# A change to a kernel

A Trainium2 kernel in raw Bass. Each change is traced through the code before it is run; then its result is given, and at the end why.

## The inputs

From the reference program:

~~~python
D_MODEL = 1024
BATCH = 1
SEQ = 512
DEPTH = 1
NSA_HEADS = 8
NSA_KV_GROUPS = 2
NSA_HPG = NSA_HEADS // NSA_KV_GROUPS
NSA_HEAD_DIM = 64
CMP_BLOCK = 32
CMP_STRIDE = 16
CMP_HIDDEN = 256
SLC_BLOCK = 64
SLC_COUNT = 16
WINDOW = 512
Q_BLOCK = 128
ROPE_THETA = 500000.0
ROPE_DIM = NSA_HEAD_DIM // 4
RET_HEADS = 4
RET_HEAD_DIM = 128
RET_CHUNK = 128
RET_ROT_BASE = 10000.0
MLP_HIDDEN = 4 * D_MODEL
NORM_EPS = 1e-6
NEG = -1e30
BIG = 1e30
NSA_Q_W = NSA_HEADS * NSA_HEAD_DIM
NSA_KV_W = NSA_KV_GROUPS * NSA_HEAD_DIM
RET_W = RET_HEADS * RET_HEAD_DIM
IN_SIZES = (NSA_Q_W, NSA_KV_W, NSA_KV_W, NSA_KV_W, NSA_KV_W, NSA_KV_W, NSA_KV_W, 3 * NSA_HEADS,
            RET_W, RET_W, RET_W, RET_W, D_MODEL, D_MODEL)
IN_WIDTH = sum(IN_SIZES)
CHUNK = 64
HEAD_DIM = 64
FOX_HEADS = 8
DSA_HEADS = 8
IDX_HEADS = 8
IDX_DIM = 32
TOPK_MAX = 256
ROPE_FRACTION = 4
D_FF = 2816
N_SUBLAYERS = 3
FOX_WIDTH = FOX_HEADS * HEAD_DIM
DSA_WIDTH = DSA_HEADS * HEAD_DIM
D_IN = sum(IN_SIZES_2)
def setup_inputs(seed=0):
    out = dict(first_inputs(seed))
    for name, value in second_inputs(seed + 1).items():
        if name != "x":
            out[name + "_2"] = value
    return out
def setup_inputs(seed=0):
    import zlib
    import numpy as np
    out = dict(_drawn_inputs(seed))
    spreads = {}
    factors = {'norm_mix': 3.777,
     'cmp_pos_k': 8.0,
     'cmp_pos_v': 3.876,
     'norm_mlp': 3.072,
     'norm_final': 2.802,
     'ada_b_2': 3.493,
     'norm_g_2': 4.241,
     'fox_f_bias_2': 64.0,
     'fox_qk_g_2': 8.0,
     'dsa_qk_g_2': 8.0}
    for name, (base, spread) in spreads.items():
        noise = np.random.default_rng([zlib.crc32(name.encode()), seed]).standard_normal(out[name].shape)
        drawn = base * np.exp(spread * noise) if base else spread * noise
        out[name] = jnp.asarray(drawn.astype(out[name].dtype))
    for name, factor in factors.items():
        out[name] = (out[name] * factor).astype(out[name].dtype)
    return out
~~~

## The kernel

This version passes the check below. Parts that the changes do not touch are left out, as marked.

~~~python
import math
from contextlib import ExitStack
import numpy as np
import concourse.bass as bass
from concourse import mybir
F32 = mybir.dt.float32
F32R = mybir.dt.float32r
I32 = mybir.dt.int32
ALU = mybir.AluOpType
ACT = mybir.ActivationFunctionType
AX = mybir.AxisListType.X
P = 128
# ... lines 13 to 18 left out
ADA_SLOTS = 2
# ... lines 20 to 39 left out
def weight_stream():
    at, n = {}, 0
    for name, count in (("nsa", 10), ("rq", 4), ("cmpk", 4), ("rk", 4), ("cmpv", 4), ("rvg", 8), ("mixb1", 12), ("mixa1", 12), ("out1", 8),
                        ("up0", 16), ("down0", 16), ("up1", 16), ("down1", 16),
# ... lines 44 to 70 left out
def plan_projection(blocks):
    chunks, per_block = [], []
    for n, b in enumerate(blocks):
        mine = []
        if b[0] in "BK":
            for c in b[4]:
                if c[0] in ("rope", "norm", "normrope"):
                    mine.append(len(chunks))
                    chunks.append(c)
        per_block.append(mine)
    turns = []
    for n in range(len(blocks) + 2):
        now = []
        if 0 <= n - 2 < len(blocks):
            now += [("perm", v) for v in per_block[n - 2] if chunks[v][0] == "normrope"]
        if 0 <= n - 1 < len(blocks):
            now += [("perm" if chunks[v][0] == "rope" else "ms", v) for v in per_block[n - 1]]
        turns.append(now)
    return chunks, turns
def mix_kernel(nc, T, out):
    with ExitStack() as ctx:
# ... lines 92 to 195 left out
        def ada_slot(u):
            return trig[:, u % ADA_SLOTS, :, :].rearrange("p a n -> p (a n)")
# ... lines 198 to 210 left out
        x_turned, x_ready = sem("x_turned"), sem("x_ready")
        vec_turned, vec_ready, vec_scaled = sem("vec_turned"), sem("vec_ready"), sem("vec_scaled")
        cond_sig, cond_ready = sem("cond_sig"), sem("cond_ready")
        ada_landed = [sem(f"ada_landed{i}") for i in range(ADA_SLOTS)]
        mod_added, mod_turned, mod_summed = (sem(n) for n in ("mod_added", "mod_turned", "mod_summed"))
# ... lines 216 to 218 left out
        gf_sq, root_ready, dn_scaled = sem("gf_sq"), sem("root_ready"), sem("dn_scaled")
# ... lines 220 to 233 left out
        up_mm, up_relu, up_t, up_hi, up_ready = (sem(n) for n in ("up_mm", "up_relu", "up_t", "up_hi", "up_ready"))
# ... lines 235 to 238 left out
        PLAN = {name: plan_projection(b) for name, b in BL.items()}
# ... lines 240 to 251 left out
        for name in BL:
            p = P0[name]
            for turn in PLAN[name][1]:
                for kind, v in turn:
# ... lines 256 to 266 left out
        for name in BL:
            for turn in PLAN[name][1]:
                for kind, v in turn:
# ... lines 270 to 290 left out
        TAIL = dict(out1=2, down1=3, f1down1=2, out2=2)
        X_BEFORE_DOWN = dict(out1=8, down0=16, down1=24, f1down0=40, f1down1=48, out2=56, f2down0=64, f2down1=72)
# ... lines 293 to 296 left out
        DOWN_K = dict(down0=16, down1=16, f1down0=12, f1down1=10, f2down0=12, f2down1=10, out1=8, out2=8)
        for d, name in enumerate(X_BEFORE_DOWN):
# ... lines 299 to 307 left out
        UNITS2 += [("dsa", i, cc) for i in range(NT) for cc in range(2)]
        BLOCKS2 = [i + 1 for _, i, _ in UNITS2]
        TURNS2 = [sum(BLOCKS2[:u]) for u in range(len(UNITS2) + 1)]
        FILL2 = [0] * 6 + [1, 2, 3, 4, 6, 8, 10, 13, 16, 19, 22, 24, 24]
        N_SELECT = 2 + 2 * (TOPK // 8)
        SELECTED = [0, 0, 4, 12, 20, 27, 34, 40, 46, 57, 68, 78, 88, 96, 102, 102, 102, 102, 102]
        at_qk, at_max, at_exp, at_nrm, at_tr, at_pt, at_pv, at_hi, at_done = (
            {ph: sem(f"{ph}_{w}") for ph in ("nsa", "fd")} for w in ("qk", "max", "exp", "nrm", "tr", "pt", "pv", "hi", "done"))
        mb_g, mb_p, mb_sig, mb_m = (sem(n) for n in ("mb_g", "mb_p", "mb_sig", "mb_m"))
        ma_g, ma_p, ma_sig, ma_m, ma_t, ma_hi = (sem(n) for n in ("ma_g", "ma_p", "ma_sig", "ma_m", "ma_t", "ma_hi"))
        masks_ready = sem("masks_ready")
        BRANCH = [(0, 0), (0, 1), (1, 0), (1, 1), (0, 2), (1, 2), (2, 0), (2, 1), (2, 2), (3, 0), (3, 1), (3, 2)]
        def branch_done(done, name, n, c, step):
            return (done, n + (5 if name[-1] == "2" else 1)) if c == 0 else (w_used, AT[name] + BRANCH.index((n, step)) + 1)
        def branch_gate(name, n, c):
# ... lines 323 to 331 stand in the diff
        for i, hs in UNITS:
            SUMS.append(SUMS[-1] + len(hs))
        ONES = col(C_AV + 1)
        def by_group(t, slot, c):
            return t[:, slot, :].rearrange("p (k g c d) -> p c k g d", k=4, g=2, c=2)[:, c]
        def by_head(t, slot, c):
            return t[:, slot, :].rearrange("p (k c g d) -> p c k g d", k=4, g=2, c=2)[:, c]
        block = ctx.enter_context(nc.Block())
        @block.sync
        def _(sp):
            def load(s, src, after=None):
                slot = AT_SLOT(s)
                if s == 1:
                    for t in range(NT):
                        sp.wait_ge(ld_x[t], 16)
# ... lines 347 to 367 left out
            def load_projection(name, w, start=0, end=N_SLABS):
                s = AT[name]
                for b in BL[name]:
# ... lines 371 to 375 left out
                    elif b[0] == "K":
# ... lines 377 to 443 left out
            load_rows("out1", T["w_out"][0], 0)
# ... lines 445 to 496 left out
        def _(pe):
            after_compress = {"rk": 1, "rvg": 2}
            def three(out_, lhi, llo, rhi, rlo, first, last):
                pe.matmul(out_, lhi, rhi, start=first, stop=False)
# ... lines 501 to 505 left out
            def turn_vectors():
                pe.wait_ge(ld_rows, 16 * N_ROW_DMAS)
                pe.wait_ge(x_ready, KD)
# ... lines 509 to 528 left out
            def idle(n, count):
                s = AT[{3: "f1up0", 4: "fox", 5: "f2up0"}[n]]
                pe.wait_ge(w_split, s + 1)
                pe.wait_ge(x_ready, X_BEFORE_NORM[n] + 2)
# ... lines 533 to 535 left out
            def token_sums(src, bank, first, last):
                for t in range(NT):
                    mm = pe.matmul(ps[:, bank, t:t + 1], src[:, t * P:t * P + P], cst[:, C_MEAN:C_MEAN + 1],
                                   start=first and t == 0, stop=last, skip_group_check=True)
# ... lines 540 to 545 left out
            def late_sum(e):
                pe.wait_ge(lt_add, 7 * (e + 1))
                token_sums(LATE[e][7], 6, True, True).then_inc(lt_sum, 1)
            def late_spread(e):
                pe.wait_ge(lt_rcp, e + 1)
                spread(1 + e, 7).then_inc(lt_all, 1)
            def projection(name, hn):
                chunks, turns = PLAN[name]
# ... lines 554 to 563 left out
                for n in range(len(blocks) + 2):
                    if n < len(blocks):
# ... lines 566 to 587 left out
                        elif b[0] == "A":
# ... lines 589 to 603 left out
                        elif b[0] == "G":
# ... lines 605 to 639 left out
                    for kind, v in turns[n]:
                        c = chunks[v]
# ... lines 642 to 694 left out
            def compress_out():
# ... lines 696 to 699 left out
                    for hc in range(2):
                        at = (2 * kv + hc) * 64
                        mm = pe.transpose(ps[:, 7, at:at + 62], hidrow[0:62, kv, P * hc:P * hc + P], cst[0:62, C_ID:C_ID + 62])
                mm.then_inc(cm_turn, 1)
                pe.wait_ge(cm_hidT, 1)
                for kv in range(2):
                    for g in range(2):
                        gs = slice(64 * g, 64 * g + 64)
                        for hc in range(2):
                            hid = hidc[:, kv, hc, N_CMP * g:N_CMP * (g + 1)]
                            if kv == 0:
                                mm = pe.matmul(ps[gs, 7, 0:N_CMP], cmpw2[:, 0, hc, :], hid, start=hc == 0, stop=hc == 1)
                            else:
                                mm = pe.matmul(ps[0:N_CMP, 7, 128 + 64 * g:192 + 64 * g], hid, cmpw2[:, 1, hc, :],
                                               start=hc == 0, stop=hc == 1)
# ... lines 715 to 721 stand in the diff
                    mm = pe.transpose(ps[:, 4 + m // 4, (m % 4) * P:(m % 4 + 1) * P], modsum(b)[:, m * P:(m + 1) * P], ident)
                mm.then_inc(mod_turned, 1)
            def index_unit(u):
                i, heads = UNITS[u]
                if u >= 1:
                    pe.wait_ge(ix_relu, u)
                n = (i + 1) * P
                for a, h in enumerate(heads):
                    rs = slice(32 * (h % 4), 32 * (h % 4) + 32)
                    mm = pe.matmul(ps[:, 6 + a % 2, a // 2 * n:a // 2 * n + n], iqT[rs, h // 4, i * P:(i + 1) * P],
                                   ikT[rs, 0, 0:n], start=True, stop=True)
                mm.then_inc(ix_mm, 1)
            def branch(name, d, k0, k1, outs, outs_ready):
                (n, step), c = BRANCH[d // 2], d % 2
                s, before = AT[name] + d // 2, 8 if name[-1] == "2" else 0
                if k0 == 0:
# ... lines 738 to 741 left out
                    elif (n, step) in ((1, 0), (0, 2)):
                        pe.wait_ge(mb_sig, before + (1 if step == 0 else 3) + c)
                    elif step == 0 and n >= 2 or (n, step) == (1, 2):
                        pe.wait_ge(mb_m, before + 2 * (n - 1) + c + 1)
                    elif step == 2:
# ... lines 747 to 755 left out
                if k1 == 4 and k1 > k0:
                    if c == 1:
                        mm.then_inc(w_used, 1)
                    elif step > 0:
                        mm.then_inc((mb_g, mb_p)[step - 1], 1)
            def nsa_attention():
# ... lines 762 to 771 left out
                def turn(u, j):
                    t, nk = TURNS1[u] + j, min(P, WIDTH1[u])
                    if j == 0:
                        pe.wait_ge(at_nrm["nsa"], u + 1)
                        if u == 0:
                            pe.wait_ge(rt_root, 4)
                    if t >= 2:
                        pe.wait_ge(at_pt["nsa"], t - 1)
                    for p in range(2):
                        for g in range(2):
                            mm = pe.transpose(ps[0:nk, 3 + t % 2, (2 * g + p) * P:(2 * g + p + 1) * P],
                                              P3[u % 3][:, 2 * p + g, j * P:j * P + nk], ident)
                    mm.then_inc(at_tr["nsa"], 1)
# ... lines 785 to 800 left out
                for r in range(n + 2):
# ... lines 802 to 805 left out
                    for j in range(nb + 1):
# ... lines 807 to 812 left out
                        if j < nb:
                            turn(r - 2, j)
# ... lines 815 to 859 left out
            def fd_attention():
# ... lines 861 to 880 left out
                def turn(u, j):
                    t = TURNS2[u] + j
                    if j == 0:
                        pe.wait_ge(at_nrm["fd"], u + 1)
                    if t >= 2:
                        pe.wait_ge(at_pt["fd"], t - 1)
                    for p in range(2):
                        for g in range(2):
                            mm = pe.transpose(ps[:, 3 + t % 2, (2 * g + p) * P:(2 * g + p + 1) * P],
                                              P3[u % 3][:, 2 * p + g, j * P:j * P + P], ident)
                    mm.then_inc(at_tr["fd"], 1)
# ... lines 892 to 914 left out
                for r in range(n + 2):
# ... lines 916 to 921 left out
                    for j in range(nb + 1):
# ... lines 923 to 927 left out
                        if j < nb:
                            turn(r - 2, j)
# ... lines 930 to 976 left out
            def up(h):
                s0, u0 = AT[f"up{h}"], 16 * h
                def blocks(i, first=False, before=()):
                    for b in range(2):
                        for q in range(2):
# ... lines 982 to 986 left out
                            for x in range(8):
                                opening = first and h == 0 and b == 0
                                c, k = (x % 2, x // 2) if opening else (x // 4, x % 4)
                                ch, kk = 2 * b + c, 4 * q + k
                                if kk == 0:
                                    if first:
                                        if h == 1:
                                            pe.wait_ge(x_ready, X_BEFORE_DOWN["down0"] + ch + 1)
                                    else:
                                        pe.wait_ge(up_relu, i * 4 + (u0 + ch - 3))
                                if opening and c == 0:
                                    pe.wait_ge(h_ready, 8 + kk + 1)
                                mm = three(ps[:, ch, :], hi[:, k, P * c:P * c + P], lo[:, k, P * c:P * c + P],
                                           hhi[:, kk, :], hlo[:, kk, :], kk == 0, kk == 7)
                                if kk == 7 and c == 0:
# ... lines 1002 to 1009 stand in the diff
                s0, u0 = AT[f"f{f + 1}up{h}"], 22 * f + 12 * h
                n = 6 - h
                x_before = X_BEFORE_DOWN[f"f{f + 1}down0"]
                def blocks(i, first=False, before=()):
                    for w, done, free in ((0, ff_g, ff_m1), (1, ff_u, ff_m2)):
                        for q in range(2):
                            j = 2 * w + q
                            if j in before:
                                before[j]()
                            pe.wait_ge(w_split, i * 4 + (s0 + j + 1))
                            hi, lo = slab(s0 + j)
                            for x in range(8):
                                opening = first and h == 0 and w == 0
                                c, k = (x % 2, x // 2) if opening else (x // 4, x % 4)
                                kk = 4 * q + k
                                if kk == 0:
                                    if first:
                                        if h == 1:
                                            pe.wait_ge(x_ready, x_before + 2 * w + c + 1)
                                    else:
                                        pe.wait_ge(free, i * 2 + (u0 + c - 1))
                                if opening and c == 0:
                                    pe.wait_ge(h_ready, 8 * hn + kk + 1)
                                mm = three(ps[:, 2 * w + c, :], hi[:, k, P * c:P * c + P], lo[:, k, P * c:P * c + P],
                                           hhi[:, kk, :], hlo[:, kk, :], kk == 0, kk == 7)
                                if kk == 7 and c == 0:
                                    mm.then_inc(done, 1)
# ... lines 1037 to 1044 stand in the diff
                blocks(0, True)
                with pe.Fori(1, n) as i:
                    blocks(i)
            def ffn(f, hn):
                for h in range(2):
                    name = f"f{f + 1}down{h}"
                    ffn_up(f, h, hn)
                    u1 = 22 * f + 12 * h + (12 if h == 0 else 10)
                    def free(m):
                        if m < 4:
                            pe.wait_ge((ff_m1, ff_m2)[m // 2], u1)
                        elif f == 0 and h == 0:
                            pe.wait_ge(mod_summed, 9)
                            if m >= 6:
                                pe.wait_ge(root_ready, 2)
                        elif h == 1:
                            pe.wait_ge(x_ready, X_BEFORE_DOWN[f"f{f + 1}down0"] + m + 1)
# ... lines 1062 to 1070 left out
            pe.wait_ge(vec_ready, 2)
            pe.wait_ge(ld_rest, 16)
            projection("nsa", 0)
            projection("rq", 0)
            compress_hidden(0)
            projection("rk", 0)
            compress_hidden(1)
            projection("rvg", 0)
            compress_out()
            retention()
            pe.wait_ge(cm_done, 3)
            pe.wait_ge(cond_ready, 1)
            pe.wait_ge(rt_sd, 16)
            nsa_attention()
            mix_last("mixa1", O1["a"], (at_done["nsa"], NT))
            down("out1", mixhi1, mixlo1, mx_ready, 0,
# ... lines 1087 to 1096 stand in the diff
            norm(4)
            projection("fox", 3)
            projection("dsa", 3)
            forget_keys()
            fd_attention()
            mix_last("mixb2", O2["b"], (at_done["fd"], 2 * NT))
            down("out2", mixhi2, mixlo2, mx_ready, 8,
                 lambda m: pe.wait_ge(ma_m if m < 2 else ma_sig, 16) if m in (0, 1, 6, 7) else None)
            norm(5)
            ffn(1, 4)
            for t in range(NT):
                for m in range(KD):
                    if t == 0:
                        pe.wait_ge(x_ready, 73 + m)
                    mm = pe.transpose(ps[:, 2 * t + m // 4, (m % 4) * P:(m % 4 + 1) * P], xT[:, m, t * P:t * P + P], ident)
# ... lines 1112 to 1114 left out
        def _(sc):
# ... lines 1116 to 1139 left out
            def norm(n, late=()):
                if n == 0:
# ... lines 1142 to 1151 left out
                    for m in (7, 6, 5, 4):
                        sc.wait_ge(x_turned, KD - m)
                        sc.activation(xT[:, m, :], ps[:, m, :], ACT.Copy).then_inc(x_ready, 1)
# ... lines 1155 to 1163 left out
                else:
                    e = STAT[n]
                    sc.activation(early[:, n + 2:n + 3], col(C_EPS), ACT.Sqrt)
                    for m in range(KD):
                        sc.wait_ge(x_ready, X_BEFORE_NORM[n] + m + 1)
# ... lines 1169 to 1185 left out
            def plain_highs(n, late):
                for m in range(KD):
                    sc.wait_ge(x_ready, X_BEFORE_NORM[n] + m + 1)
# ... lines 1189 to 1194 left out
            def projection(name, hooks={}):
                chunks, turns = PLAN[name]
# ... lines 1197 to 1199 left out
                for n in range(len(BL[name]) + 2):
                    if n in hooks:
                        hooks[n]()
                    if n < len(BL[name]):
# ... lines 1204 to 1215 left out
                        for c in (b[4] if b[0] in "BK" else ()):
# ... lines 1217 to 1220 left out
                            elif c[0] == "silu":
# ... lines 1222 to 1256 left out
                    for kind, _ in turns[n]:
# ... lines 1258 to 1394 left out
                                exponentials(r, 1)
                        if j < nb:
                            copy_turned(r - 2, j)
                    filled(r)
                outputs(7)
            def forget():
                z, e = score[0:8, 0, :], score[0:8, 1, :]
                sc.wait_ge(pj_ev, GEND["fox"])
                sc.activation(z, narrowT[0:8, :], ACT.Identity, bias=foxb[:, 0:1]).then_inc(f_z, 1)
                sc.wait_ge(f_e, 1)
                sc.activation(e, e, ACT.Exp, scale=-1.0).then_inc(f_l, 1)
                sc.wait_ge(f_e, 2)
                sc.activation(e, e, ACT.Ln).then_inc(f_l, 1)
            def forget_keys():
                sc.wait_ge(f_copied, 1)
# ... lines 1410 to 1416 stand in the diff
                    else:
                        sc.wait_ge(w_used, AT[f"up{h}"] + n + 1)
                    sc.activation(st[:, n % 4, :], ps[:, n % 4, :], ACT.Relu).then_inc(up_relu, 1)
                    if n >= 1:
                        load_modulation(unit, unit + counts[n - 1])
                        unit += counts[n - 1]
                    if h == 0 and 1 <= n <= 4:
                        late_squares(0, 2 * n - 2, 2 * n)
                    if h == 0 and n == 14:
                        sc.wait_ge(lt_all, 1)
                        sc.activation(rstd[:, :], ps[:, 7, :], ACT.Copy).then_inc(root_ready, 1)
                    sc.wait_ge(up_t, u0 + n + 1)
                    sc.activation(hidhi[:, n, :], tmp[:, n % 4, :], ACT.Copy).then_inc(up_hi, 1)
                    if n % 2:
                        for q in range(2):
                            high(AT[f"up{h}"] + SLOTS + n - 1 + q)
            def highs_and_modulation(name, unit, end, late=0):
                K, s0 = DOWN_K[name], AT[name] + SLOTS
                for k in range(K):
                    load_modulation(unit + k, min(unit + k + 1, end))
                    if k < K - late:
                        high(s0 + k)
            def ffn_up(f, h):
                u0 = 22 * f + 12 * h
                def chunks(i, units=(0, 0)):
                    at = lambda c, k: i * 2 + (u0 + c + k)
                    for c in range(2):
                        if c == 0:
                            sc.wait_ge(ff_g, i + (11 * f + 6 * h + 1))
                        else:
                            sc.wait_ge(w_used, i * 4 + (AT[f"f{f + 1}up{h}"] + 2))
                        sc.activation(st[:, c, :], ps[:, c, :], ACT.Sigmoid).then_inc(ff_sig, 1)
                    load_modulation(*units)
                    for q in range(2):
                        high(AT[f"f{f + 1}up{h}"] + SLOTS + q + 4 * i) if isinstance(i, int) else \
                            high(AT[f"f{f + 1}up{h}"] + SLOTS + q, i)
                    for c in range(2):
                        sc.wait_ge(ff_m2, at(c, 1))
                        o = hidhi[:, 2 * i + c, :] if isinstance(i, int) else hidhi[:, bass.ds(i * 2 + c, 1), :].rearrange(
                            "p k n -> p (k n)")
                        sc.activation(o, tmp[:, 2 + c, :], ACT.Copy).then_inc(ff_hi, 1)
                    for q in range(2, 4):
                        high(AT[f"f{f + 1}up{h}"] + SLOTS + q + 4 * i) if isinstance(i, int) else \
# ... lines 1460 to 1468 stand in the diff
                            sc.wait_ge(lt_sum, 2)
                            sc.activation(root[:, 2, :], ps[:, 6, 0:NT], ACT.Sqrt, bias=col(C_EPS)).then_inc(lt_root, 1)
                        elif i == 5:
                            sc.wait_ge(lt_all, 2)
                            sc.activation(rstd[:, :], ps[:, 7, :], ACT.Copy).then_inc(root_ready, 1)
                    return
                chunks(0)
                with sc.Fori(1, 6 - h) as i:
                    chunks(i)
            def small_weights(count, parts):
                for lo, src in parts:
                    sc.dma_start(wsm[:, :, lo:lo + src.shape[2]], src).then_inc(ld_wsm, 16)
            sc.dma_start(cst[:, 0:C_HD128], T["consts"][:, 0:C_HD128]).then_inc(ld_cst, 16)
            for t in range(NT):
                sc.dma_start(xrow[:, t, :], T["x"][0, t * P:(t + 1) * P, :]).then_inc(ld_x[t], 16)
            with nc.allow_non_contiguous_dma(reason="9 narrow columns"):
                sc.dma_start(cst[:, C_MISC:C_END], T["consts"][:, C_MISC:C_END]).then_inc(ld_misc, 16)
            vectors = [(V_MIX, T["norm_mix"][0]), (V_MLP, T["norm_mlp"][0]), (V_FINAL, T["norm_final"]),
                       (V_G2, T["norm_g_2"][0].rearrange("s d -> (s d)")), (V_C, T["c_2"][0]), (V_ADAB, T["ada_b_2"][0])]
            for at, v in vectors:
                n = v.shape[0] // P
                sc.dma_start(rows[at:at + n, 0:P], v.rearrange("(r p) -> r p", p=P)).then_inc(ld_rows, 16)
            for at, v in ((V2_PEK, T["cmp_pos_k"][0]), (V2_PEV, T["cmp_pos_v"][0])):
# ... lines 1492 to 1507 left out
            def load_modulation(start, end):
                for u in range(start, end):
                    b, k = u // KD, u % KD
                    if u >= ADA_SLOTS:
                        sc.wait_ge(mod_added, u - ADA_SLOTS + 1)
                    sc.dma_start(ada_slot(u), ada[k * P:(k + 1) * P, b * D:(b + 1) * D])\
                      .then_inc(ada_landed[u % ADA_SLOTS], 16)
# ... lines 1515 to 1529 left out
            sc.wait_ge(cm_blk, 1)
            shift_dmas(1)
            compress_sigmoids(0)
            projection("rk")
            compress_sigmoids(1)
            sc.dma_start(dmat[:, :, :], T["decay"].rearrange("p (h n) -> p h n", h=4)).then_inc(ld_dmat, 16)
            projection("rvg")
            retention()
            nsa_attention()
            sc.wait_ge(wsm_ready, 1)
            win2 = T["w_in_2"][0].rearrange("(k p) n -> p k n", p=P)
            sc.wait_ge(pj_ev, GEND["nsa"])
            with nc.allow_non_contiguous_dma(reason="48 narrow columns"):
                small_weights(2, [(0, win2[:, :, W2["ff"]:W2["ff"] + 8]), (8, win2[:, :, W2["ik"]:W2["ik"] + 40])])
            mix_last("mixa1", mixhi1)
            load_modulation(0, ADA_SLOTS)
# ... lines 1546 to 1554 stand in the diff
            sc.dma_start(posi[:, :], T["positions_2"].broadcast_to([P, S])).then_inc(ld_pos, 16)
            highs_of_rows("f1down0")
            for tb in range(2):
                sines((tb, 1))
            ffn_up(0, 1)
            highs_of_rows("f1down1", 2)
            norm(4, [AT["f1down1"] + DOWN_K["f1down1"] - k + SLOTS for k in range(TAIL["f1down1"], 0, -1)])
            projection("fox")
            projection("dsa", {1: forget})
            forget_keys()
            fd_attention()
            mix_last("mixb2", mixhi2)
            highs_of_rows("out2", 2)
            norm(5, [AT["out2"] + DOWN_K["out2"] - k + SLOTS for k in range(TAIL["out2"], 0, -1)])
            ffn_up(1, 0)
            highs_of_rows("f2down0")
# ... lines 1571 to 1578 left out
        def _(v_):
# ... lines 1580 to 1585 left out
            def copy_x(chunks):
                for m in chunks:
                    ve.wait_ge(x_turned, KD - m)
                    ve.tensor_copy(xT[:, m, :], ps[:, m, :]).then_inc(x_ready, 1)
            def norm(n):
                ve.wait_ge(n_root, STAT[n] + 1)
                ve.reciprocal(root[:, n, :], root[:, n, :]).then_inc(n_rcp, 1)
                if n == 0:
# ... lines 1594 to 1597 left out
                    ve.wait_ge(x_ready, KD)
# ... lines 1599 to 1632 left out
            def late_root(e):
                if e == 0:
                    ve.wait_ge(lt_sum, 1)
                    link(ve.tensor_scalar(root[:, 1, :], ps[:, 6, 0:NT], col(C_EPS), None, ALU.add))
                else:
                    ve.wait_ge(lt_root, 1)
                ve.reciprocal(root[:, 1 + e, :], root[:, 1 + e, :]).then_inc(lt_rcp, 1)
            def final_norm():
                ve.wait_ge(root_ready, 2)
                for m in range(KD):
                    ve.scalar_tensor_tensor(out=xT[:, m, :], in0=xT[:, m, :], scalar=vec[:, V_FINAL + m:V_FINAL + m + 1],
                                            in1=rstd[:, :], op0=ALU.mult, op1=ALU.mult).then_inc(x_ready, 1)
# ... lines 1645 to 1664 left out
            def projection(name, table_base, hooks={}):
                chunks, turns = PLAN[name]
# ... lines 1667 to 1669 left out
                for n in range(len(BL[name]) + 2):
# ... lines 1671 to 1682 left out
                    for kind, v in turns[n]:
                        c = chunks[v]
# ... lines 1685 to 1747 left out
            def nsa_attention():
# ... lines 1749 to 1786 left out
                first = gates[:, 0, :].rearrange("p (h b) -> p h b", b=3)[:, :, 0]
                link(ve.tensor_scalar(first, first, col(C_AV), None, ALU.mult))
# ... lines 1789 to 1911 left out
            def select(x):
# ... lines 1913 to 1918 left out
                elif step == N_SELECT - 1:
                    ve.tensor_scalar(sel[:, i, 0:(i + 1) * P], w, (NEG + TAKEN) / 2, NEG, ALU.is_gt, ALU.mult)\
                      .then_inc(ix_sel, 1)
                elif step % 2:
# ... lines 1923 to 1925 left out
            def down(name, scale=None, n=None):
                for m in range(KD):
                    ve.wait_ge(*DOWN_DONE[name, m])
                    if name in ("down0", "down1"):
                        if m == 0:
                            ve.wait_ge(root_ready, 1)
                        ve.tensor_tensor(ps[:, m, :], ps[:, m, :], rstd[:, :], ALU.mult).then_inc(dn_scaled, 1)
                        ve.wait_ge(dn_scaled, (8 if name == "down1" else 0) + m + 1)
                    if scale is None:
                        ve.tensor_tensor(xT[:, m, :], xT[:, m, :], ps[:, m, :], ALU.add).then_inc(x_ready, 1)
                    else:
                        ve.scalar_tensor_tensor(out=xT[:, m, :], in0=ps[:, m, :], scalar=scale[:, m:m + 1], in1=xT[:, m, :],
                                                op0=ALU.mult, op1=ALU.add).then_inc(x_ready, 1)
                    if n == 1 and m >= 1:
                        plain_low(n, m - 1)
                    elif n in STAT and 2 <= m <= 6:
# ... lines 1942 to 1944 left out
            def modulation(start, end):
                for u in range(start, end):
                    b, k = u // KD, u % KD
                    w, total, c = ada_slot(u), modsum(b), vec[:, V_C + k:V_C + k + 1]
                    ve.wait_ge(ada_landed[u % ADA_SLOTS], 16 * (u // ADA_SLOTS) + 16)
                    if k == 0:
                        if b >= 2:
                            ve.wait_ge(mod_turned, b - 1)
                        ins = ve.tensor_scalar(total, w, c, None, ALU.mult)
                    else:
                        ve.wait_ge(mod_added, u)
                        ins = ve.scalar_tensor_tensor(out=total, in0=w, scalar=c, in1=total, op0=ALU.mult, op1=ALU.add)
                    ins.then_inc(mod_added, 1)
            def modulation_sum(b):
                ve.wait_ge(mod_turned, b + 1)
                ins = ve.tensor_reduce(mod[:, KD * b:KD * b + KD],
                                       ps[:, 4:6, :].rearrange("p a (m n) -> p (a m) n", n=P), AX, ALU.add)
                ins.then_inc(mod_summed, 1)
                if b % 3 < 2:
                    return
                j = b // 3
                mine = slice(24 * j, 24 * j + 24)
                ve.wait_ge(mod_summed, b + 1)
                link(ve.tensor_tensor(mod[:, mine], mod[:, mine], vec[:, V_ADAB + 24 * j:V_ADAB + 24 * j + 24], ALU.add))
                link(ve.scalar_tensor_tensor(out=geff[:, 8 * j:8 * j + 8], in0=mod[:, 24 * j + 8:24 * j + 16], scalar=1.0,
                                             in1=vec[:, V_G2 + 8 * j:V_G2 + 8 * j + 8], op0=ALU.add, op1=ALU.mult))
                if j == 0:
                    link(ve.tensor_tensor(gfin[:, :], geff[:, 0:8], vec[:, V_FINAL:V_FINAL + 8], ALU.mult))
                if j != 1:
# ... lines 1974 to 1988 stand in the diff
                    ve.wait_ge(up_hi, at)
                    ve.tensor_tensor(hidlo[:, n, :], tmp[:, c, :], hidhi[:, n, :].bitcast(F32), ALU.subtract)\
                      .then_inc(up_ready, 1)
                    if h == 0 and 4 <= n <= 10:
                        late_add(0, n - 3)
                    if n in sums:
                        modulation_sum(sums[n])
                        modulation(unit, unit + counts[n])
# ... lines 1997 to 2007 stand in the diff
                        else:
                            ve.wait_ge(w_used, i * 4 + (AT[f"f{f + 1}up{h}"] + 4))
                        ve.wait_ge(ff_m1, at(c))
                        if not first:
                            ve.wait_ge(ff_ready, i * 2 + (u0 + c - 1))
                        ve.tensor_tensor(tmp[:, 2 + c, :], ps[:, 2 + c, :], tmp[:, c, :], ALU.mult).then_inc(ff_m2, 1)
                    for c in range(2):
                        ve.wait_ge(ff_hi, at(c))
                        pick = lambda t: t[:, 2 * i + c, :] if isinstance(i, int) else \
                            t[:, bass.ds(i * 2 + c, 1), :].rearrange("p k n -> p (k n)")
# ... lines 2018 to 2037 stand in the diff
                    chunks(i)
            def ffn(f, scale):
                for h in range(2):
                    ffn_up(f, h)
                    if f == 0 and h == 0:
                        final_norm()
                        trig_tables(1)
                    down(f"f{f + 1}down{h}", scale, 4 if f == 0 and h == 1 else None)
            def split_small(b):
                ve.wait_ge(ld_wsm, 16 if b == 0 else 48)
                n = 24 if b == 0 else 48
                ve.tensor_copy(wsmhi[:, :, 0:n], wsm[:, :, 0:n]).then_inc(wsm_hi, 1)
                ve.wait_ge(wsm_hi, b + 1)
                ve.tensor_tensor(wsmlo[:, :, 0:n], wsm[:, :, 0:n], wsmhi[:, :, 0:n].bitcast(F32), ALU.subtract)\
                  .then_inc(wsm_ready, 1)
# ... lines 2053 to 2057 left out
            trig_tables(0)
            ve.wait_ge(ld_rest, 16)
            ve.memset(cmask[:, 0:S - P], 0.0)
            ve.tensor_copy(cmask[:, S - P:S], col(C_CAUSAL, P)).then_inc(masks_ready, 1)
            split_small(0)
            projection("nsa", 0)
            compress_blocks(0)
            projection("rq", 0)
            compress_hidden(0)
            compress_blocks(1)
            projection("rk", 0)
            compress_hidden(1)
            projection("rvg", 0)
            compress_out()
            retention()
            nsa_attention()
# ... lines 2074 to 2084 stand in the diff
            norm(4)
            projection("fox", 4)
            projection("dsa", 4, {1: forget})
            index_prepare()
            forget_low()
            fd_attention()
            mix_last("mixb2", part2, mixhi2, mixlo2)
            down("out2", mod[:, 40:48], 5)
            norm(5)
            ffn(1, mod[:, 64:72])
def constants():
    c = np.zeros((P, C_END), np.float32)
    r = np.arange(P)
    c[:, C_ID:C_ID + P] = np.eye(P)
    c[:, C_MEAN:C_MEAN + P] = 1.0 / D
    c[:, C_HD128:C_HD128 + P] = 1.0 / 128
    c[:, C_HD64:C_HD64 + P] = (r[:, None] // 64 == r[None, :] // 64) / 64.0
    for at, width, rot in ((C_PN, 64, 16), (C_PR, 128, 128), (C_PI, 32, 8)):
        half = rot // 2
        for m in range(P):
# ... lines 2105 to 2107 left out
            elif d < rot:
# ... lines 2109 to 2152 left out
~~~

## The check

Each version is built for the chip and then run in the instruction-level simulator with its race detector on. The run must end, and the outputs must be finite and agree with the reference within bounds. A version can fail by a data race, a semaphore race, a deadlock, NaN or inf, wrong values, a read of memory that it has not written, or a refusal by the build. The simulator fills memory that was never written with NaN and refuses most reads of bytes that still belong to an earlier tile. The race detector takes semaphore waits and drains, with what follows from them, as order. Queue order serves between TensorE's matmuls and transposes, except in the row-tile case below; on another engine it does not order a compute instruction's write after an earlier compute instruction's read, whatever the distance. It also counts as data races, when nothing orders them, two engines on one PSUM bank and 32-partition quadrant, reads included; two matmuls from different row tiles of one tiling mode into one bank and quadrant; and two Pool instructions in which different Q7 cores both read or both write the same 16 partitions, the cores being counted from each operand's start partition. A wait on an engine's compute instruction covers its earlier compute instructions. Most reads of SBUF or PSUM bytes last written under another tensor's name are refused, padding included.

## Change 1, to the kernel above

~~~diff
--- before.py
+++ after.py
@@ -323,9 +323,10 @@
             if name == "mixb1":
                 return (gsig2 if n == 1 else gsig)[:, c, :]
             return (gsig3 if n == 1 else gsig2)[:, c, :]
-        MOD_UP0 = [2, 2] + [1] * 12 + [0, 0]
+        MOD_UP0 = [1] * 8 + [0] * 8
         MOD_UP1 = [0] * 4 + [1] * 8 + [0] * 4
-        MOD_FFN = [0, 0] + [2] * 8 + [0, 0]
+        MOD_MID = [(0, 0), (48, 50), (54, 56), (60, 62), (66, 68), (0, 0)]
+        MOD_END = [(46, 48), (50, 54), (56, 60), (62, 66), (68, 72), (0, 0)]
         UNITS = [(1, (2 * a, 2 * a + 1, 2 * a + 4, 2 * a + 5)) for a in range(2)]
         UNITS += [(i, range(2 * a, 2 * a + 2)) for i in (2, 3) for a in range(4)]
         SUMS = [0]
@@ -715,7 +716,7 @@
                 mm.then_inc(cm_out, 1)
             def turn_modulation(b):
                 pe.wait_ge(mod_added, KD * (b + 1))
-                pe.wait_ge(x_ready, X_BEFORE_DOWN["down0"] + 6 if b >= 2 else X_BEFORE_DOWN["out1"] + 6)
+                pe.wait_ge(x_ready, X_BEFORE_DOWN["down1" if b >= 4 else "down0" if b >= 1 else "out1"] + 6)
                 if b >= 1:
                     pe.wait_ge(mod_summed, b)
                 for m in range(KD):
@@ -1002,8 +1003,8 @@
                                     mm.then_inc(up_mm, 1)
                             mm.then_inc(w_used, 1)
                 turn = lambda b: lambda: turn_modulation(b)
-                turns = ({2: {1: turn(0)}, 3: {0: lambda: late_sum(0), 3: lambda: (turn_modulation(1), late_spread(0))}},
-                         {0: {3: turn(2)}, 1: {3: turn(3)}, 3: {3: turn(4)}})[h]
+                turns = ({3: {1: lambda: (turn_modulation(0), late_sum(0)), 3: lambda: late_spread(0)}},
+                         {0: {3: turn(1)}, 1: {3: turn(2)}, 3: {1: turn(3)}})[h]
                 for i in range(4):
                     blocks(i, i == 0, turns.get(i, {}))
             def ffn_up(f, h, hn):
@@ -1037,8 +1038,8 @@
                             mm.then_inc(w_used, 1)
                 if f == 0 and h == 0:
                     turn = lambda b: lambda: turn_modulation(b)
-                    turns = {0: {3: turn(5)}, 1: {3: turn(6)}, 3: {0: lambda: late_sum(1), 3: turn(7)},
-                             5: {0: lambda: late_spread(1), 3: turn(8)}}
+                    turns = {0: {3: turn(4)}, 1: {3: turn(5)}, 3: {0: lambda: (late_sum(1), turn_modulation(6))},
+                             4: {3: turn(7)}, 5: {0: lambda: late_spread(1), 3: turn(8)}}
                     for i in range(n):
                         blocks(i, i == 0, turns.get(i, {}))
                     return
@@ -1087,10 +1088,10 @@
                  lambda m: pe.wait_ge(ma_m if m < 2 else ma_sig, 8) if m in (0, 1, 6, 7) else None)
             up(0)
             down("down0", hidhi, hidlo, up_ready, 0, lambda m: pe.wait_ge(up_relu, 12 + m + 1) if m < 4
-                 else pe.wait_ge(mod_summed, 2) if m < 6 else pe.wait_ge(root_ready, 1))
+                 else pe.wait_ge(mod_summed, 1) if m < 6 else pe.wait_ge(root_ready, 1))
             up(1)
             down("down1", hidhi, hidlo, up_ready, 16,
-                 lambda m: pe.wait_ge(up_relu, 28 + m + 1) if m < 4 else pe.wait_ge(mod_summed, 5) if m < 6
+                 lambda m: pe.wait_ge(up_relu, 28 + m + 1) if m < 4 else pe.wait_ge(mod_summed, 4) if m < 6
                  else pe.wait_ge(x_ready, 16 + m + 1))
             norm(3)
             ffn(0, 2)
@@ -1410,7 +1411,7 @@
                 sc.activation(FThl[:, :], ps[:, 5, :], ACT.Copy).then_inc(f_hi, 1)
             def up(h):
                 u0 = 16 * h
-                counts, unit = ((MOD_UP0, ADA_SLOTS), (MOD_UP1, 32 + ADA_SLOTS))[h]
+                counts, unit = ((MOD_UP0, ADA_SLOTS), (MOD_UP1, 24 + ADA_SLOTS))[h]
                 for n in range(16):
                     if n % 2 == 0:
                         sc.wait_ge(up_mm, 8 * h + n // 2 + 1)
@@ -1460,9 +1461,9 @@
                             high(AT[f"f{f + 1}up{h}"] + SLOTS + q, i)
                 if f == 0 and h == 0:
                     for i in range(6):
-                        chunks(i, (min(58 + 4 * max(0, i - 2), 72), min(58 + 4 * max(0, i - 1), 72)))
-                        if i == 0:
-                            load_modulation(56, 58)
+                        ahead = lambda units: (min(units[0] + ADA_SLOTS, 72), min(units[1] + ADA_SLOTS, 72)) if units[1] else units
+                        chunks(i, ahead(MOD_MID[i]))
+                        load_modulation(*ahead(MOD_END[i]))
                         if i < 2:
                             late_squares(1, 4 * i, 4 * i + 4)
                         elif i == 3:
@@ -1546,9 +1547,9 @@
             highs_of_rows("out1", 2)
             plain_highs(1, [AT["out1"] + DOWN_K["out1"] - k + SLOTS for k in range(TAIL["out1"], 0, -1)])
             up(0)
-            highs_and_modulation("down0", 16 + ADA_SLOTS, 32 + ADA_SLOTS)
+            highs_and_modulation("down0", 8 + ADA_SLOTS, 24 + ADA_SLOTS)
             up(1)
-            highs_and_modulation("down1", 40 + ADA_SLOTS, 56, 3)
+            highs_and_modulation("down1", 32 + ADA_SLOTS, 46 + ADA_SLOTS, 3)
             norm(3, [AT["down1"] + DOWN_K["down1"] - k + SLOTS for k in range(TAIL["down1"], 0, -1)])
             ffn_up(0, 0)
             sc.wait_ge(mod_turned, 8)
@@ -1974,15 +1975,15 @@
                     link(ve.tensor_scalar(mod[:, 24 * j + 16:24 * j + 24], mod[:, 24 * j + 16:24 * j + 24], 0.5, None,
                                           ALU.mult))
             def up(h):
-                counts, unit = ((MOD_UP0, 0), (MOD_UP1, 32))[h]
-                sums = ({8: 0, 15: 1}, {2: 2, 6: 3, 15: 4})[h]
+                counts, unit = ((MOD_UP0, 0), (MOD_UP1, 24))[h]
+                sums = ({12: 0}, {2: 1, 6: 2, 13: 3})[h]
                 for n in range(16):
                     c, at = n % 4, 16 * h + n + 1
                     ve.wait_ge(up_relu, at)
                     if n >= 4:
                         ve.wait_ge(up_ready, at - 4)
                     ve.tensor_tensor(tmp[:, c, :], st[:, c, :], st[:, c, :], ALU.mult).then_inc(up_t, 1)
-                    if h == 0 and n == 12:
+                    if h == 0 and n == 13:
                         late_root(0)
                     if n not in sums:
                         modulation(unit, unit + counts[n])
@@ -1997,11 +1998,12 @@
                     unit += counts[n]
             def ffn_up(f, h):
                 u0 = 22 * f + 12 * h
-                def chunks(i, first=False):
+                def chunks(i, first=False, middle=lambda: None):
                     at = lambda c: i * 2 + (u0 + c + 1)
                     for c in range(2):
                         ve.wait_ge(ff_sig, at(c))
                         ve.tensor_tensor(tmp[:, c, :], ps[:, c, :], st[:, c, :], ALU.mult).then_inc(ff_m1, 1)
+                    middle()
                     for c in range(2):
                         if c == 0:
                             ve.wait_ge(ff_u, i + (11 * f + 6 * h + 1))
@@ -2018,20 +2020,21 @@
                         ve.tensor_tensor(pick(hidlo), tmp[:, 2 + c, :], pick(hidhi).bitcast(F32), ALU.subtract)\
                           .then_inc(ff_ready, 1)
                 if f == 0 and h == 0:
-                    sums = {0: 5, 1: 6, 3: 7, 5: 8}
+                    sums = {0: 4, 1: 5, 3: 6, 4: 7}
+                    def middle_of(i):
+                        modulation(*MOD_MID[i])
+                        if i == 5:
+                            modulation_sum(8)
                     for i in range(6):
-                        chunks(i, i == 0)
+                        if i == 4:
+                            late_root(1)
+                        chunks(i, i == 0, lambda: middle_of(i))
                         if i in sums:
                             modulation_sum(sums[i])
-                        if i == 0:
-                            modulation(54, 56)
                         if i < 2:
                             for m in range(max(1, 4 * i), 4 * i + 4):
                                 late_add(1, m)
-                        elif i == 4:
-                            late_root(1)
-                        if 1 <= i < 5:
-                            modulation(52 + 4 * i, 56 + 4 * i)
+                        modulation(*MOD_END[i])
                     return
                 chunks(0, True)
                 with ve.Fori(1, 6 - h) as i:
@@ -2074,11 +2077,11 @@
             mix_last("mixa1", [partb[:, k, :] for k in range(KD)], mixhi1, [mixlo1[:, k, :] for k in range(KD)])
             down("out1", None, 1)
             up(0)
-            modulation(16, 32)
+            modulation(8, 24)
             split_small(1)
             down("down0")
             up(1)
-            modulation(40, 54)
+            modulation(32, 46)
             down("down1", None, 3)
             norm(3)
             ffn(0, mod[:, 16:24])
~~~

### Trace

1. The hunks in order.
 - Tables: MOD_UP0, MOD_UP1 (same values), and MOD_MID / MOD_END replacing MOD_FFN. MOD_MID and MOD_END hold indices of the 72 modulation units, 9 batches of 8.
 - `turn_modulation`: the x_ready gate by batch, guarding PSUM banks 4 and 5.
 - PE `up`: new positions for turns 0 to 3, `late_sum(0)` and `late_spread(0)` (banks 4 to 7).
 - PE `ffn_up`: new positions for turns 4 to 8 and the late sum.
 - PE gates of down0/down1: mod_summed 1 and 4 in place of 2 and 5.
 - Scalar `up`: the second start is 24 + ADA_SLOTS. Scalar `ffn_up`: loads follow the tables through `ahead`. Scalar main: ranges 10..26 and 34..48.
 - Vector `up`: sums {12:0} and {2:1, 6:2, 13:3}; `late_root(0)` at n=13.
 - Vector `ffn_up`: a `middle` hook, new sums, and modulation moved to the end of each trip. Vector main: ranges 8..24 and 32..46.

2. Coverage of units on Vector. `up(0)` takes 0..7 (n=0..7), then `modulation(8, 24)`. `up(1)` takes 24..31 at n=4..11, then `modulation(32, 46)`. The ffn takes 46-47, 48-49, 50-53, 54-55, 56-59, 60-61, 62-65, 66-67 and 68-71. All 72 appear once and in order.

3. Coverage of loads on Scalar. Units 0 and 1 are preloaded; `up(0)` loads 2..9 at n=1..8; down0 loads 10..25. `up(1)` loads 26..33 at n=5..12. down1, over K=16 trips capped at 48, loads 34..47. In the ffn, `ahead` gives (48,50), (50,52), (52,56), (56,58), (58,62), (62,64), (64,68), (68,70), (70,72). No unit is missed or doubled, and `min(..., 72)` cuts the last pair.

4. Can turn 0 hang in `up(0)`? PE at i=3, j=1 waits mod_added 8, met by Vector at n=7, and x_ready 14, met by the out1 adds of banks 0 to 5. `late_sum(0)` waits lt_add 7, met by Vector at n=10. Both belong to chunks finished in trips i=1 and i=2. Vector's sum 0 at n=12 then finds mod_turned 1. No cycle here.

5. Does `late_spread(0)` at i=3, j=3 wait for something behind it? It needs lt_rcp 1 from `late_root(0)` at n=13. Chunk 13 completes with slab j=1 (w_used AT+14), before j=3. Scalar's lt_all wait at n=14 comes after chunk 14, whose slab follows the spread on PE. Closed by the wait order.

6. Is batch buffer reuse safe? Unit 16 waits mod_turned 1 (turn 0). Unit 24 at `up(1)` n=4 waits mod_turned 2 (turn 1 at i=0, j=3). Unit 32 waits 3, and unit 40 waits 4 (turn 3 at i=3, j=1). Each turn precedes its waiter. `modsum` itself is in left-out lines, but the wait `mod_turned, b - 1` is unchanged.

7. Banks 4 and 5. Turn 1 waits x_ready 22, so down0's banks 0 to 5 are consumed. Turn b waits mod_summed b, so the previous sum's read is complete. down0's m=4,5 waits mod_summed 1, exactly sum 0; down1's waits 4, exactly sum 3 at n=13. Turn 4 waits x_ready 30. These gates match the new numbering.

8. Turn 3 in `up(1)`: mod_added 32 needs unit 31 at Vector n=11. Scalar loads unit 31 at n=10, waiting mod_added 30 (Vector n=9). PE stands at i=3, j=1 with chunks 8 to 11 complete. It closes on those counts.

9. Entering the ffn, mod_added is 46, and units 46 and 47 have been loaded. Scalar trip 0 runs `chunks(0, (0, 0))`, then `load_modulation(*ahead(MOD_END[0]))` = `load_modulation(48, 50)`. Its first wait is `sc.wait_ge(mod_added, u - ADA_SLOTS + 1)` with u=48, so mod_added 47. Only after that load does Scalar reach `late_squares(1, 0, 4)`.

10. Who raises mod_added to 47? Vector trip 0 has an empty middle (MOD_MID[0] = (0, 0)), then `modulation_sum(4)`, then `late_add(1, m)` for m=1,2,3, and last `modulation(46, 48)`. Unit 46 therefore stands behind three late adds.

11. Can those late adds run before Scalar's squares? `late_squares` is called only in Scalar's program. For e=1, squares 0..3 are issued after the load pair of trip 0. The body of `late_add` is left out. It adds squares that Scalar produces, and PE's `lt_add, 7 * (e + 1)` counts seven adds per norm, so m=1..3 consume squares 0..3. Adds without a wait for them would race on the same bytes, so the passing version must have that wait.

12. Does `modulation_sum(4)` escape the problem? Turn 4 at PE i=0, j=3 needs mod_added 40, mod_summed 4 and x_ready 30, all met. Vector passes it and stops at `late_add(1, 1)`.

13. The cycle: Scalar waits for mod_added 47 before its squares, and Vector waits for the squares before unit 46. Both queues issue in order and no other engine increments either value. The removed text had `modulation(54, 56)` ahead of the late adds, which satisfied Scalar's `load_modulation(56, 58)` (mod_added 55) first. That edge is gone. It depends on no timing.

14. Remaining places. From trip 1 on, MOD_MID[1] (48,50) would sit in the middle. Scalar's load of unit 50 waits mod_added 49, reached by Vector's middle part before it needs ff_hi from Scalar. That placement is sound, but trip 1's end repeats the inversion: Scalar's `load_modulation(52, 56)` waits mod_added 51 before `late_squares(1, 4, 8)`, while Vector's `late_add(1, 4..7)` precedes unit 50. `late_root(1)` before trip 4 waits lt_root, fed by Scalar at i=3 after `late_sum(1)`; no new cycle there.

15. Weighing: the `up` and down phases close on their counts. The first fault met is the crossed order of loads and squares in ffn trip 0, certain on every schedule given the wait inside the unprinted `late_add`. Were that wait absent, the adds would race with Scalar instead, which a passing kernel excludes. The forecast is a deadlock between Scalar and Vector.

Verdict before the run: it deadlocks (chance of passing: 4 in 100).

### Result

The version deadlocked.

~~~text
DeadlockException: Deadlock detected!
simulate(): machine quiescent with 7 timeline(s) still parked — deadlock:
  Core 0: ACT waits for DVE, DVE waits for ACT.
  The program has branches, so an instruction said to be still to come may never run.
  Core 0: ACT is stuck at I-11525 (DMACopy, kernel.py:1514): mod_added (Sem131) is 46 and must be >= 47. DVE I-14165 (TensorScalarPtr, kernel.py:1957) would add 1, but comes 6 instructions after I-14156, where DVE is stuck; 25 more instructions would add to it.
  Core 0: DVE is stuck at I-14156 (TensorTensor, kernel.py:1633): lt_sq (Sem139) is 8 and must be >= 10. ACT I-11528 (Activation, kernel.py:1195) would add 1, but comes 2 instructions after I-11525, where ACT is stuck; 7 more instructions would add to it.
  Core 0: SP is stuck at I-15620 (FusedRegOps, just before kernel.py:406): w_split (Sem105) is 138 and must be >= 139. PL I-1399 (TensorTensor, kernel.py:473) adds 1 on each pass of its loop, and PL is stuck in that loop at I-1399; 6 more instructions would add to it.
  Core 0: PL is stuck at I-1399 (TensorTensor, kernel.py:473): w_hi (Sem104) is 138 and must be >= 139. ACT I-11542 (Activation, kernel.py:1132) would add 1, but comes 11 instructions after I-11525, where ACT is stuck; 114 more instructions would add to it.
  Core 0: PE is stuck at I-5668 (EventSemaphore, just before kernel.py:723): mod_added (Sem131) is 46 and must be >= 48. DVE I-14165 (TensorScalarPtr, kernel.py:1957) would add 1, but comes 6 instructions after I-14156, where DVE is stuck; 25 more instructions would add to it.
~~~

## Trying a fix

Steps 13 and 14 found it: ACT waits for `mod_added` 47 at 46; DVE waits for `lt_sq` 10 at 8. PE, SP and PL follow. `modulation(*MOD_END[i])` must precede the late adds, as `modulation(54, 56)` did; this mends trips 0 and 1 and keeps Scalar's order.

~~~diff
--- before.py
+++ after.py
@@ -2032,8 +2032,8 @@
                         if i in sums:
                             modulation_sum(sums[i])
+                        modulation(*MOD_END[i])
                         if i < 2:
                             for m in range(max(1, 4 * i), 4 * i + 4):
                                 late_add(1, m)
-                        modulation(*MOD_END[i])
                     return
                 chunks(0, True)
~~~

Units 46 and 47 have landed, so Vector raises `mod_added` to 48 and Scalar reaches its squares. In trip 1 units 50 to 53 alternate with loads 52 to 55, whose last wait is 54. Turns 5 to 8 find 48, 56, 64 and 72 in time. The remaining risk is a hidden race or a wait in left-out lines; the printed counts close, so a pass is likely. Chance of passing: 87 in 100.

The patched version passed the check.

The run confirms that moving one line frees both trips 0 and 1; the patched version was not run on a chip. The patch cures the crossed order and adds no wait. It gives up only the late adds standing ahead of `modulation(*MOD_END[i])` in those two trips. The tables, turns and gates of the change remain, though no run tested any of these hunks alone, and the printed code shows no further place to mend.

## Why change 1 failed

The deciding rule comes from the code's waits together with in-order issue on each engine: two engines stop for good when each is to raise, behind its own wait, the count that the other waits for. Before the change Vector's `modulation(54, 56)` stood ahead of its late adds. A chip would hang too: the Trainium skill's debugging page lists unsatisfiable semaphore waits as a cause. That is not run on a chip.

The trace in hindsight. The forecast of a deadlock was right, and steps 9 to 13 decided it. Step 1's list is loose, since `late_spread(0)`, `late_sum(1)` and turn 8 keep the trip and slab they had before. It also says that Vector's modulation moved to the end of each trip, but in trips 1 to 4 a modulation call already stood there; only the call of trip 0 moved behind the late adds. The verdict does not rest on either point. Step 11 inferred the wait inside the left-out body of `late_add`, and the message bears it out. PE stopping at 48 agrees with step 12: turn 4 had passed and turn 5 was next. Step 14's second inversion, in trip 1, was never reached in the failing run; in the patched version the same moved line removes it.

To carry over. When one side of a counted exchange between in-order engines is moved, or a wait is added to it, compare its place on each engine with every other exchange between them. Here the load's wait on `mod_added` preceded the squares that Vector needed before it could raise `mod_added`.
